# A change to a kernel

A Trainium2 kernel in Tile for eight cores. Each change is traced through the code before it is run; then its result is given, and at the end why.

## The inputs

From the reference program:

~~~python
D_MODEL = 1024
BATCH = 1
SEQ = 512
DEPTH = 1
HEAD_DIM = 64
N_Q_HEADS = D_MODEL // HEAD_DIM
N_KV_HEADS = N_Q_HEADS // 4
D_CONV = D_MODEL
CONV_WIDTH = 3
WINDOW = 128
BLOCK = 128
D_FF = ((8 * D_MODEL // 3 + 127) // 128) * 128
EPS = 1e-6
SPLITS = [D_CONV, D_CONV, D_CONV,
          N_Q_HEADS * HEAD_DIM, N_KV_HEADS * HEAD_DIM, N_KV_HEADS * HEAD_DIM,
          D_MODEL, D_MODEL]
D_IN = sum(SPLITS)
kernel_name = "hybrid_gated_conv_swa_encoder_block"
_drawn_inputs = setup_float32
def setup_float32(seed: int = 0) -> dict:
    key = jax.random.key(0)
    ks = jax.random.split(key, 16)
    nrm = jax.random.normal
    f32 = jnp.float32
    L, D = DEPTH, D_MODEL
    return {
        "x": nrm(ks[0], (BATCH, SEQ, D), f32),
        "c": nrm(ks[1], (BATCH, D), f32),
        "w_ada": nrm(ks[2], (L, D, 6 * D), f32) * (0.5 * D ** -0.5),
        "b_ada": nrm(ks[3], (L, 6 * D), f32) * 0.01,
        "norm1_gain": 1.0 + 0.02 * nrm(ks[4], (L, D), f32),
        "w_in": nrm(ks[5], (L, D, D_IN), f32) * D ** -0.5,
        "conv_w": nrm(ks[6], (L, CONV_WIDTH, D_CONV), f32) * CONV_WIDTH ** -0.5,
        "q_gain": 1.0 + 0.02 * nrm(ks[7], (L, HEAD_DIM), f32),
        "k_gain": 1.0 + 0.02 * nrm(ks[8], (L, HEAD_DIM), f32),
        "sink": 0.5 * nrm(ks[9], (L, N_Q_HEADS), f32),
        "w_o": nrm(ks[10], (L, D, D), f32) * D ** -0.5,
        "norm2_gain": 1.0 + 0.02 * nrm(ks[11], (L, D), f32),
        "w_up": nrm(ks[12], (L, D, 2 * D_FF), f32) * D ** -0.5,
        "ffn_conv_w": nrm(ks[13], (L, CONV_WIDTH, D_FF), f32) * CONV_WIDTH ** -0.5,
        "ffn_conv_b": 0.01 * nrm(ks[14], (L, D_FF), f32),
        "w_down": nrm(ks[15], (L, D_FF, D), f32) * D_FF ** -0.5,
    }
def setup_float32(seed=0):
    import zlib
    import numpy as np
    out = dict(_drawn_inputs(seed))
    spreads = {}
    factors = {'b_ada': 4.606,
     'norm1_gain': 7.692,
     'q_gain': 200.0,
     'k_gain': 200.0,
     'sink': 8.0,
     'norm2_gain': 64.0,
     'ffn_conv_b': 200.0}
    for name, (base, spread) in spreads.items():
        noise = np.random.default_rng([zlib.crc32(name.encode()), seed]).standard_normal(out[name].shape)
        drawn = base * np.exp(spread * noise) if base else spread * noise
        out[name] = __import__('jax').numpy.asarray(drawn.astype(out[name].dtype))
    for name, factor in factors.items():
        out[name] = (out[name] * factor).astype(out[name].dtype)
    return out
def setup_inputs():
    return {k: jnp.asarray(v).astype(jnp.bfloat16) for k, v in setup_float32(0).items()}
~~~

## The kernel

This version passes the check below.

~~~python
import numpy as np
import ml_dtypes
from concourse import mybir
import concourse.bass as bass
ALL = ("core_a", "core_b", "hbm")
def input_shard_spec():
    return {
        "c": (None, ALL),
        "w_ada": (None, ALL, None),
        "conv_w": (None, None, ALL),
        "sink": (None, ALL),
        "ffn_conv_w": (None, None, ALL),
        "ffn_conv_b": (None, ALL),
    }
def kernel(tc, ins, outs):
    nc = tc.nc
    bf = mybir.dt.bfloat16
    f32 = mybir.dt.float32
    A = mybir.AluOpType
    F = mybir.ActivationFunctionType
    EPS = 1e-6
    G8 = [list(range(8))]
    x, w_ada, w_in = ins["x"][0], ins["w_ada"][0], ins["w_in"][0]
    w_o, w_up, w_down = ins["w_o"][0], ins["w_up"][0], ins["w_down"][0]
    out = outs[0][0]
    q = np.arange(128)[:, None]
    j = np.arange(384)[None, :]
    dist = np.abs(q + 128 - j)
    nd = np.where(dist <= 128, -dist.astype(np.float32), np.float32(-1e32))
    sel = np.zeros((128, 128), np.float32)
    sel[0:64, 0:64] = sel[0:64, 64:128] = np.eye(64)
    cst_d = nc.inline_tensor(np.concatenate([np.eye(128, dtype=np.float32), sel, nd], 1).astype(ml_dtypes.bfloat16), name="cst")
    slopes = (2.0 ** (-8.0 * np.arange(1, 17) / 16)).astype(np.float32).reshape(8, 2)
    half = np.repeat([[1.0, 0.0], [0.0, 1.0]], 4, axis=0).astype(np.float32)
    sl_d = nc.inline_tensor(np.concatenate([slopes, half], 1), name="slopes")
    def after(inst, dep):
        tc.add_manual_dep(inst.ins, dep.ins.name,
                          mybir.DependencyInfo(mybir.DependencyClass.Sync, mybir.DependencyReason.DATA),
                          reason="keep the DMA queues free for the exchange")
    with tc.sbuf_pool(name="sb", bufs=1) as P, tc.psum_pool(name="ps", bufs=1) as PS, \
            tc.sbuf_pool(name="wk", bufs=2) as W:
        def bank(tag, shape=(128, 512), dt=f32):
            return PS.tile(list(shape), dt, name=tag, tag=tag, bufs={"mm": 3, "sc": 2, "pT": 1, "oT": 1, "sm": 1}[tag])
        xg = [P.tile([128, 8, 128], bf, name=f"xg{i}") for i in range(4)]
        mod1 = P.tile([128, 8, 16], f32, name="mod1")
        mod2 = P.tile([128, 8, 32], f32, name="mod2")
        zr = P.tile([128, 8, 128], bf, name="zr")
        hp = [P.tile([128, 8, 128], bf, name=f"hp{i}") for i in range(4)]
        sqr = P.tile([128, 8, 128], bf, name="sqr")
        actr = [P.tile([128, 8, 128], bf, name=f"actr{i}") for i in range(3)]
        fing = [P.tile([128, 8, 256], bf, name=f"fing{i}") for i in range(2)]
        bufs = xg + [mod1, mod2, zr, sqr] + hp + actr + fing
        with tc.collective(replica_groups=G8, sems=17, shared_outs=[b[:] for b in bufs]) as cc, \
                tc.manual_schedule():
            sem = iter(cc.sems)
            def send(dst, src, how, pattern):
                s = next(sem)
                inc = cc.remote_dma_broadcast_einops(dst[:], src, remote_sem=s, **{how: pattern})
                trig = cc.last_trigger
                cc.wait_inc(s, inc, acquire=[dst[:]])
                return trig
            ld = nc.sync.dma_start
            gd = nc.gpsimd.dma_start
            cT = P.tile([128, 1], bf, name="cT")
            prN = P.tile([24, 128], bf, name="prN")
            prQ = P.tile([8, 128], bf, name="prQ")
            prB = P.tile([64, 128], bf, name="prB")
            cst = P.tile([128, 640], bf, name="cst_sb")
            ident, sel2, negd = cst[:, 0:128], cst[0:64, 128:256], cst[:, 256:640]
            wada1 = P.tile([128, 2048], bf, name="wada1")
            xs = P.tile([64, 1024], bf, name="xs")
            SEC = {"q": 3072, "cc": 1024, "cu": 2048, "cb": 0, "ga": 4608, "gb": 5632}
            win = {}
            wkv = P.tile([128, 8, 2, 64], bf, name="w_kv")
            def load_win(nm):
                win[nm] = P.tile([128, 8, 128], bf, name="w_" + nm)
                return ld(out=win[nm][:], in_=w_in[:, bass.ds(pid * 128 + SEC[nm], 128)].rearrange("(k p) c -> p k c", p=128))
            sd = nc.scalar.dma_start
            nc.scalar.preload_act_table_set("natural_log_exp_and_others")
            sd(out=wada1[:, 0:1024], in_=w_ada[:, 0:1024])
            sd(out=cT[:], in_=ins["c"].rearrange("o p -> p o"))
            sd(out=cst[:, 0:256], in_=cst_d[:, 0:256])
            sd(out=prN[0:8, :], in_=ins["norm1_gain"][0].rearrange("(k p) -> k p", p=128))
            sd(out=prN[8:24, :], in_=ins["b_ada"][0, 0:2048].rearrange("(k p) -> k p", p=128))
            pid = nc.sync.partition_id()
            ld(out=xs[:], in_=x[bass.ds(pid * 64, 64), :])
            ld(out=wada1[:, 1024:2048], in_=w_ada[:, 1024:2048])
            load_win("q")
            kvo = (pid // 2) * 64
            for r in range(2):
                ld(out=wkv[:, :, r, :], in_=w_in[:, bass.ds(kvo + 4096 + 256 * r, 64)].rearrange("(k p) c -> p k c", p=128))
            nc.vector.memset(prB[:], 0.0)
            sinkb = P.tile([128, 2], bf, name="sinkb")
            slp = P.tile([128, 4], f32, name="slp")
            for i, nm in enumerate(("q_gain", "k_gain")):
                gd(out=prQ[i:i + 1, :].rearrange("p (h c) -> p h c", h=2), in_=ins[nm][0:1, :].unsqueeze(1).to_broadcast([1, 2, 64]))
            gd(out=prQ[2:5, :], in_=ins["conv_w"][0])
            gd(out=sinkb[:], in_=ins["sink"][0:1, :].to_broadcast([128, 2]))
            ld(out=slp[:], in_=sl_d[bass.ds(pid, 1), :].to_broadcast([128, 4]))
            ld(out=prB[0:8, :], in_=ins["norm2_gain"][0].rearrange("(k p) -> k p", p=128))
            ld(out=prB[32:64, :], in_=ins["b_ada"][0, 2048:6144].rearrange("(k p) -> k p", p=128))
            for jj in range(3):
                n = 128 if jj < 2 else 96
                ld(out=prB[12 + 3 * jj:15 + 3 * jj, 0:n], in_=ins["ffn_conv_w"][0, :, 128 * jj:128 * jj + n])
            ld(out=prB[21:23, :], in_=ins["ffn_conv_b"][0, 0:256].rearrange("(k p) -> k p", p=128))
            ld(out=prB[23:24, 0:96], in_=ins["ffn_conv_b"][0:1, 256:352])
            eps = P.tile([128, 1], f32, name="eps")
            nc.vector.memset(eps[:], EPS)
            ones = P.tile([128, 512], bf, name="ones")
            nc.vector.memset(ones[:], 1.0)
            oblk = P.tile([128, 128], bf, name="oblk")
            nc.vector.memset(oblk[:], 0.0)
            nc.vector.memset(oblk[0:64, 0:64], 1.0)
            nc.vector.memset(oblk[64:128, 64:128], 1.0)
            wps = bank("sm")
            for _ in range(7):
                nc.tensor.matmul(wps[:], lhsT=ones[:, 0:128], rhs=ones[:], start=True, stop=True)
            def warm(k, tag="sm"):
                wps = bank(tag)
                for _ in range(k):
                    nc.tensor.matmul(wps[:], lhsT=ones[:, 0:128], rhs=ones[:], start=True, stop=True)
            def matvec(wt, n, bada, name, tag="sc"):
                ps = bank(tag)
                for jj in range(n):
                    nc.tensor.matmul(ps[:, jj:jj + 1], lhsT=wt[:, jj * 128:(jj + 1) * 128], rhs=cact[:], start=True, stop=True)
                ms = P.tile([128, n], f32, name=name)
                return ms, nc.vector.scalar_tensor_tensor(ms[:], bada, 0.125, ps[:, 0:n], op0=A.mult, op1=A.add)
            ce = P.tile([128, 1], f32, name="ce")
            cact = P.tile([128, 1], bf, name="cact")
            nc.scalar.activation(ce[:], cT[:], F.Exp, scale=-1.0)
            nc.vector.tensor_scalar(ce[:], ce[:], 1.0, None, op0=A.add)
            nc.vector.reciprocal(ce[:], ce[:])
            nc.vector.tensor_tensor(cact[:], ce[:], cT[:], op=A.mult)
            sqs = P.tile([64, 1024], bf, name="sqs")
            ss = P.tile([64, 3], f32, name="ss")
            nc.scalar.activation(sqs[:, 0:512], xs[:, 0:512], F.Square, accum_out=ss[:, 0:1])
            nc.vector.tensor_tensor_reduce(sqs[:, 512:1024], xs[:, 512:1024], xs[:, 512:1024], 1.0 / 1024, EPS, A.mult, A.add, ss[:, 1:2])
            nc.scalar.activation(ss[:, 2:3], ss[:, 0:1], F.Ln, scale=1.0 / 1024, bias=ss[:, 1:2])
            nc.scalar.activation(ss[:, 2:3], ss[:, 2:3], F.Exp, scale=-0.5)
            warm(3)
            pn = bank("sc", (128, 32), bf)
            nc.tensor.transpose(pn[:, 0:24], prN[:], cst[0:24, 0:24])
            prNT = P.tile([128, 24], f32, name="prNT")
            nc.vector.tensor_copy(prNT[:], pn[:, 0:24])
            dgx = P.tile([64, 64], bf, name="dgx")
            nc.vector.tensor_scalar(dgx[:], cst[0:64, 0:64], ss[:, 2:3], None, op0=A.mult)
            ms1, ms1_op = matvec(wada1, 16, prNT[:, 8:24], "ms1")
            send(mod1, ms1[:], "repeat", "R p f -> S p R f")
            xl = P.tile([128, 4, 128], bf, name="xl")
            for i in range(4):
                tp = bank(("mm", "mm", "mm", "oT")[i], (128, 2, 64))
                for k in range(2):
                    nc.tensor.matmul(tp[:, k, :], lhsT=xs[:, (2 * i + k) * 128:(2 * i + k + 1) * 128], rhs=dgx[:], start=True, stop=True)
                if i % 2 == 0:
                    nc.vector.tensor_copy(xl[:, i, :], tp[:].rearrange("p k t -> p (k t)"))
                else:
                    xl_op = nc.scalar.copy(xl[:, i, :], tp[:].rearrange("p k t -> p (k t)"))
                send(xg[i], xl[:, i, :], "repeat", "R p f -> S p R f")
            warm(11)
            m1 = P.tile([128, 16], f32, name="m1")
            nc.vector.tensor_reduce(m1[:], mod1[:].rearrange("p r j -> p j r"), axis=mybir.AxisListType.X, op=A.add)
            a1 = P.tile([128, 8], f32, name="a1")
            nc.vector.scalar_tensor_tensor(a1[:], m1[:, 8:16], 1.0, prNT[:, 0:8], op0=A.add, op1=A.mult)
            hT = P.tile([128, 8, 512], bf, name="hT")
            for k in range(8):
                o = hT[:, k, :].rearrange("p (r t) -> p r t", r=8)
                i_ = xg[k // 2][:, :, (k % 2) * 64:(k % 2) * 64 + 64]
                if k % 2 == 1:
                    nc.scalar.activation(o, i_, F.Identity, scale=a1[:, k:k + 1], bias=m1[:, k:k + 1])
                else:
                    nc.vector.tensor_scalar(o, i_, a1[:, k:k + 1], m1[:, k:k + 1], op0=A.mult, op1=A.add)
            after(ld(out=cst[:, 256:640], in_=cst_d[:, 256:640]), xl_op)
            for nm in ("gb", "cc", "cu", "ga", "cb"):
                load_win(nm)
            chunks = []
            def ldq(out, in_, gate_op=None):
                d = ld(out=out, in_=in_)
                if len(chunks) > 2:
                    after(d, chunks[-3])
                if gate_op is not None:
                    after(d, gate_op)
                chunks.append(d)
            wada2 = P.tile([128, 4096], bf, name="wada2")
            for i in range(2):
                ldq(wada2[:, i * 2048:(i + 1) * 2048], w_ada[:, 2048 + i * 2048:4096 + i * 2048])
            half_c = (pid // 4) * 512
            xo = P.tile([128, 512], bf, name="xo")
            ldq(xo[:], x[bass.ds((pid % 4) * 128, 128), bass.ds(half_c, 512)])
            wo = P.tile([128, 8, 512], bf, name="wo")
            for i in range(2):
                ldq(wo[:, 4 * i:4 * i + 4, :], w_o[i * 512:(i + 1) * 512, bass.ds(half_c, 512)].rearrange("(k p) c -> p k c", p=128))
            wua = P.tile([128, 8, 352], bf, name="wua")
            wug = P.tile([128, 8, 352], bf, name="wug")
            for wt, o in ((wua, 0), (wug, 2816)):
                for i in range(2):
                    ldq(wt[:, 4 * i:4 * i + 4, :], w_up[i * 512:(i + 1) * 512, bass.ds(pid * 352 + o, 352)].rearrange("(k p) c -> p k c", p=128))
            wd = [P.tile([128, 8, 512], bf, name=f"wd{i}") for i in range(3)]
            wdv = w_down.rearrange("(r f) c -> f r c", r=8)
            def load_wd(i, gate_op=None):
                jj, r = i // 4, 2 * (i % 4)
                n = 128 if jj < 2 else 96
                ldq(wd[jj][:n, r:r + 2, :], wdv[jj * 128:jj * 128 + n, r:r + 2, bass.ds(half_c, 512)], gate_op)
            for i in range(6):
                load_wd(i)
            def proj_mm(ps, lhs, ks=range(8)):
                for k in ks:
                    nc.tensor.matmul(ps[:], lhsT=lhs(k), rhs=hT[:, k, :], start=(k == 0), stop=(k == 7))
            def wl(nm):
                return lambda k: win[nm][:, k, :]
            qps = bank("mm")
            kps = bank("mm")
            kvl = lambda k: wkv[:, k, :, :]
            ppq = bank("pT", (128, 32), bf)
            for i in range(4):
                ks = range(2 * i, 2 * i + 2)
                proj_mm(qps, wl("q"), ks)
                if i < 3:
                    proj_mm(kps, kvl, ks)
                if i == 2:
                    nc.tensor.transpose(ppq[:, 0:5], prQ[0:5, :], cst[0:5, 0:5])
            prQT = P.tile([128, 5], f32, name="prQT")
            nc.vector.tensor_copy(prQT[:], ppq[:, 0:5])
            cwf = prQT[:, 2:5]
            qkg = P.tile([128, 1], f32, name="qkg")
            nc.vector.scalar_tensor_tensor(qkg[:], prQT[:, 0:1], 0.125, prQT[:, 1:2], op0=A.mult, op1=A.mult)
            nsink = P.tile([128, 2], f32, name="nsink")
            nc.vector.tensor_scalar(nsink[:], sinkb[:], -1.0, None, op0=A.mult)
            bias = P.tile([128, 2, 384], f32, name="bias")
            for h in range(2):
                nc.vector.tensor_scalar(bias[:, h, :], negd, slp[:, h:h + 1], None, op0=A.mult)
            sbs = {}
            for n in range(3):
                w = 384 if n else 256
                sbs[n] = P.tile([128, 2, 385], f32, name=f"sbs{n}")
                nc.gpsimd.tensor_copy(sbs[n][:, :, w], nsink[:])
            sbs[3] = sbs[0]
            sqq = W.tile([128, 512], bf, name="sqt")
            nc.scalar.activation(sqq[:], qps[:], F.Square)
            proj_mm(kps, kvl, range(6, 8))
            qss = bank("sc")
            nc.tensor.matmul(qss[:], lhsT=oblk[:], rhs=sqq[:], start=True, stop=True)
            def rstd(pss):
                r = W.tile([128, 512], f32, name="rqk")
                nc.scalar.activation(r[:], pss[:], F.Ln, scale=1.0 / 64, bias=eps[:])
                nc.scalar.activation(r[:], r[:], F.Exp, scale=-0.5)
                return r
            rq = rstd(qss)
            kvs = P.tile([128, 512], bf, name="kvs")
            nc.vector.tensor_copy(kvs[:], kps[:])
            sqk = W.tile([128, 512], bf, name="sqt")
            nc.vector.tensor_tensor(sqk[0:64, :], kvs[0:64, :], kvs[0:64, :], op=A.mult)
            qn = P.tile([128, 512], bf, name="qn")
            nc.vector.scalar_tensor_tensor(qn[:], qps[:], qkg[:], rq[:], op0=A.mult, op1=A.mult)
            gbp = bank("mm")
            proj_mm(gbp, wl("gb"), range(0, 2))
            kss = bank("sc")
            nc.tensor.matmul(kss[:], lhsT=ones[0:64, 0:128], rhs=sqk[0:64, :], start=True, stop=True)
            proj_mm(gbp, wl("gb"), range(2, 4))
            kd = bank("sc")
            nc.tensor.matmul(kd[:], lhsT=sel2, rhs=kvs[0:64, :], start=True, stop=True)
            vps = bank("pT", (128, 4, 64), bf)
            for t in range(4):
                nc.tensor.transpose(vps[:, t, :], kvs[64:128, t * 128:(t + 1) * 128], cst[64:128, 64:128])
            proj_mm(gbp, wl("gb"), range(4, 8))
            rk = rstd(kss)
            nc.scalar.preload_act_table(F.Tanh)
            vt = P.tile([128, 4, 64], bf, name="vt")
            nc.vector.tensor_copy(vt[:], vps[:])
            kn = P.tile([128, 512], bf, name="kn")
            nc.vector.tensor_tensor(kn[:], kd[:], rk[:], op=A.mult)
            st = {}
            def scores(n):
                k0, k1 = max(0, n - 1), min(3, n + 1)
                nk = k1 - k0 + 1
                w = nk * 128
                off = (k0 - (n - 1)) * 128
                m = W.tile([128, 2], f32, name="m")
                den = W.tile([128, 2], f32, name="den")
                p = W.tile([128, 2, 386], bf, name="p")
                for h in range(2):
                    sc = bank("sc")
                    nc.tensor.matmul(sc[:, 0:w], lhsT=qn[64 * h:64 * h + 64, n * 128:(n + 1) * 128],
                                     rhs=kn[64 * h:64 * h + 64, k0 * 128:k0 * 128 + w], start=True, stop=True)
                    nc.vector.tensor_tensor_reduce(sbs[n][:, h, 0:w], sc[:, 0:w], bias[:, h, off:off + w], -1.0,
                                                   nsink[:, h:h + 1], A.add, A.min, m[:, h:h + 1])
                st[n] = (k0, nk, p, den, m)
            def exps(n):
                k0, nk, p, den, m = st[n]
                w = nk * 128
                for h in range(2):
                    nc.scalar.activation(p[:, h, 0:w + 1], sbs[n][:, h, 0:w + 1], F.Exp, scale=-1.0, bias=m[:, h:h + 1], accum_out=den[:, h:h + 1])
            def pscale(n):
                k0, nk, p, den, m = st[n]
                nc.vector.reciprocal(den[:], den[:])
                for h in range(2):
                    nc.vector.tensor_scalar(p[:, h, 0:nk * 128], p[:, h, 0:nk * 128], den[:, h:h + 1], None, op0=A.mult)
            def ptrans(n):
                k0, nk, p, den, m = st[n]
                pT = bank("pT", (128, 2, 3, 128), bf)
                pTs = W.tile([128, 2, 3, 128], bf, name="pTs")
                for h in range(2):
                    for kb in range(nk):
                        nc.tensor.transpose(pT[:, h, kb, :], p[:, h, kb * 128:(kb + 1) * 128], ident)
                st[n] = (k0, nk, pTs, pT)
            def pcopy(n):
                k0, nk, pTs, pT = st[n]
                nc.scalar.copy(pTs[:, :, 0:nk, :], pT[:, :, 0:nk, :])
            z = P.tile([128, 2, 512], bf, name="z")
            z1 = P.tile([128, 512], f32, name="z1")
            z2 = P.tile([128, 512], f32, name="z2")
            tb = P.tile([128, 512], f32, name="tb")
            def pv(n):
                k0, nk, pTs, _ = st[n]
                oT = bank("oT", (128, 128))
                for h in range(2):
                    for kb in range(nk):
                        nc.tensor.matmul(oT[64 * h:64 * h + 64, :], lhsT=vt[:, k0 + kb, :],
                                         rhs=pTs[:, h, kb, :], start=(kb == 0), stop=(kb == nk - 1))
                st[n] = oT
            def gate(n):
                sl = slice(n * 128, (n + 1) * 128)
                nc.vector.scalar_tensor_tensor(z2[:, sl], tb[:, sl], 1.0, st[n][:], op0=A.add, op1=A.mult)
            nc.scalar.activation(tb[:], gbp[:], F.Tanh, scale=0.5)
            ccp, cup, gap, cbp = bank("mm"), None, None, None
            proj_mm(ccp, wl("cc"), range(0, 2))
            ppb = bank("sm", (128, 64), bf)
            nc.tensor.transpose(ppb[:], prB[:], cst[0:64, 0:64])
            scores(0)
            exps(0)
            prBT = P.tile([128, 64], f32, name="prBT")
            nc.vector.tensor_copy(prBT[:], ppb[:])
            g2n = P.tile([128, 4], f32, name="g2n")
            nc.vector.tensor_scalar(g2n[:], prBT[:, 0:4], slp[:, 2:3], None, op0=A.mult)
            nc.vector.scalar_tensor_tensor(g2n[:], prBT[:, 4:8], slp[:, 3:4], g2n[:], op0=A.mult, op1=A.add)
            fcw = lambda n, tap, jj: prBT[0:n, 12 + 3 * jj + tap:13 + 3 * jj + tap]
            fcb = lambda n, jj: prBT[0:n, 21 + jj:22 + jj]
            proj_mm(ccp, wl("cc"), range(2, 6))
            scores(1)
            exps(1)
            proj_mm(ccp, wl("cc"), range(6, 8))
            pscale(0)
            cup = bank("mm")
            proj_mm(cup, wl("cu"), range(0, 3))
            scores(2)
            ptrans(0)
            pcopy(0)
            exps(2)
            ccs = P.tile([128, 512], f32, name="ccs")
            nc.scalar.copy(ccs[:], ccp[:])
            proj_mm(cup, wl("cu"), range(3, 6))
            pscale(1)
            pv(0)
            scores(3)
            proj_mm(cup, wl("cu"), range(6, 8))
            ptrans(1)
            pcopy(1)
            exps(3)
            gate(0)
            pscale(2)
            ms2, _ = matvec(wada2, 32, prBT[:, 32:64], "ms2", "sm")
            t_m2 = send(mod2, ms2[:], "repeat", "R p f -> S p R f")
            xop = bank("sm", (128, 4, 128), bf)
            for k in range(4):
                nc.tensor.transpose(xop[:, k, :], xo[:, k * 128:(k + 1) * 128], ident)
            xoT = P.tile([128, 4, 128], f32, name="xoT", tag="w_q")
            nc.scalar.copy(xoT[:], xop[:])
            gap = bank("mm")
            proj_mm(gap, wl("ga"), range(0, 3))
            pv(1)
            ptrans(2)
            u = P.tile([128, 512], f32, name="u")
            nc.vector.tensor_tensor(u[:], cup[:], ccs[:], op=A.mult)
            cv = P.tile([128, 512], f32, name="cv")
            nc.scalar.activation(cv[:], u[:], F.Copy, scale=cwf[:, 1:2])
            pcopy(2)
            gate(1)
            pscale(3)
            proj_mm(gap, wl("ga"), range(3, 8))
            pv(2)
            ptrans(3)
            nc.vector.scalar_tensor_tensor(cv[:, 1:512], u[:, 0:511], cwf[:, 0:1], cv[:, 1:512], op0=A.mult, op1=A.add)
            nc.vector.scalar_tensor_tensor(cv[:, 0:511], u[:, 1:512], cwf[:, 2:3], cv[:, 0:511], op0=A.mult, op1=A.add)
            gate(2)
            ta = P.tile([128, 512], f32, name="ta")
            nc.scalar.activation(ta[:], gap[:], F.Tanh, scale=0.5)
            pcopy(3)
            wv_ = P.tile([128, 512], f32, name="wv_", tag="ccs")
            nc.vector.scalar_tensor_tensor(wv_[:], ta[:], 1.0, cv[:], op0=A.add, op1=A.mult)
            cbs = []
            zsl = (slice(0, 256), slice(256, 416), slice(416, 512))
            for i in range(3):
                cbp = bank("mm", (128, zsl[i].stop - zsl[i].start))
                for k in range(8):
                    nc.tensor.matmul(cbp[:], lhsT=win["cb"][:, k, :], rhs=hT[:, k, zsl[i]], start=(k == 0), stop=(k == 7))
                    if i == 0 and k == 5:
                        pv(3)
                        gate(3)
                cbs.append(cbp)
            warm(4)
            m2t = P.tile([128, 32], f32, name="m2t")
            nc.vector.tensor_reduce(m2t[:], mod2[:].rearrange("p r j -> p j r"), axis=mybir.AxisListType.X, op=A.add)
            m2 = m2t[:]
            sh2 = P.tile([128, 8], bf, name="sh2")
            nc.vector.tensor_copy(sh2[:], m2[:, 8:16])
            for i in range(3):
                sl = zsl[i]
                nc.vector.tensor_tensor(z1[:, sl], cbs[i][:], wv_[:, sl], op=A.mult)
                nc.vector.tensor_tensor(z[:, 0, sl], z1[:, sl], z2[:, sl], op=A.add)
                if i < 2:
                    nc.scalar.copy(z[:, 1, sl], z[:, 0, sl])
                else:
                    nc.vector.tensor_copy(z[:, 1, sl], z[:, 0, sl])
            t_z = send(zr, z[:].rearrange("p d (g t) -> p (d g) t", g=4), "rearrange", "R p S t -> S p R t")
            nc.scalar.preload_act_table_set("natural_log_exp_and_others")
            m2h = m2.rearrange("p (s h b) -> p s h b", s=4, h=2)
            mo = P.tile([128, 4, 4], f32, name="mo")
            nc.vector.tensor_scalar(mo[:], m2h[:, :, 0, :], slp[:, 2:3], None, op0=A.mult)
            nc.vector.scalar_tensor_tensor(mo[:], m2h[:, :, 1, :], slp[:, 3:4], mo[:], op0=A.mult, op1=A.add)
            g1h = P.tile([128, 4], f32, name="g1h")
            nc.vector.tensor_scalar(g1h[:], mo[:, 0, :], 0.5, None, op0=A.mult)
            a2 = P.tile([128, 4], f32, name="a2")
            nc.vector.scalar_tensor_tensor(a2[:], mo[:, 2, :], 1.0, g2n[:], op0=A.add, op1=A.mult)
            g1a = P.tile([128, 4], f32, name="g1a")
            nc.vector.tensor_tensor(g1a[:], g1h[:], a2[:], op=A.mult)
            xoa = P.tile([128, 4, 128], f32, name="xoa", tag="w_kv")
            nc.gpsimd.tensor_tensor(xoa[:], xoT[:], a2[:].unsqueeze(2).to_broadcast([128, 4, 128]), op=A.mult)
            NB = [128, 128, 96]
            shp = bank("sm")
            for gi, wt in ((0, wua), (1, wug)):
                for jj in range(3):
                    n = NB[jj]
                    for k in range(8):
                        nc.tensor.matmul(shp[0:n, gi * 3 + jj:gi * 3 + jj + 1], lhsT=wt[:, k, jj * 128:jj * 128 + n], rhs=sh2[:, k:k + 1],
                                         start=(k == 0), stop=(k == 7))
            x1 = P.tile([128, 4, 128], f32, name="x1", tag="w_gb")
            sq1 = P.tile([128, 4, 128], f32, name="sq1")
            sqb = P.tile([128, 128], bf, name="sqb")
            yps = []
            for b in range(4):
                yp = bank(("mm", "mm", "mm", "pT")[b], (128, 128))
                for r in range(8):
                    nc.tensor.matmul(yp[:], lhsT=wo[:, r, b * 128:(b + 1) * 128], rhs=zr[:, r, :], start=(r == 0), stop=(r == 7))
                hs = P.tile([128, 128], bf, name=f"hs{b}")
                nc.vector.scalar_tensor_tensor(hs[:], yp[:], g1a[:, b:b + 1], xoa[:, b, :], op0=A.mult, op1=A.add)
                send(hp[b], hs[:], "repeat", "R p t -> S p R t")
                nc.vector.scalar_tensor_tensor(x1[:, b, :], yp[:], g1h[:, b:b + 1], xoT[:, b, :], op0=A.mult, op1=A.add)
                nc.scalar.activation(sq1[:, b, :], x1[:, b, :], F.Square)
                if b > 1:
                    nc.vector.tensor_tensor(sq1[:, 0, :], sq1[:, 0, :], sq1[:, b - 1, :], op=A.add)
            nc.vector.tensor_tensor(sqb[:], sq1[:, 0, :], sq1[:, 3, :], op=A.add)
            t_sq = send(sqr, sqb[:], "repeat", "R p t -> S p R t")
            for i in range(6, 12):
                load_wd(i, t_sq)
            shb = P.tile([128, 6], f32, name="shb")
            for c0, c1, n in ((0, 2, 128), (2, 3, 96), (3, 5, 128), (5, 6, 96)):
                nc.vector.tensor_copy(shb[0:n, c0:c1], shp[0:n, c0:c1])
            bt = P.tile([128, 3], f32, name="bt")
            am = [P.tile([128, 514], f32 if jj else bf, name=f"am{jj}", ) for jj in range(3)]
            dg = P.tile([128, 3, 128], bf, name="dg")
            for tap in range(3):
                nc.gpsimd.tensor_scalar(dg[:, tap, :], ident, fcw(128, tap, 0), None, op0=A.mult)
            for jj in range(3):
                n = NB[jj]
                nc.vector.tensor_tensor(bt[0:n, jj:jj + 1], fcw(n, 0, jj), fcw(n, 1, jj), op=A.add)
                nc.vector.tensor_tensor(bt[0:n, jj:jj + 1], bt[0:n, jj:jj + 1], fcw(n, 2, jj), op=A.add)
                nc.vector.tensor_tensor(bt[0:n, jj:jj + 1], bt[0:n, jj:jj + 1], shb[0:n, jj:jj + 1], op=A.mult)
                nc.vector.tensor_tensor(bt[0:n, jj:jj + 1], bt[0:n, jj:jj + 1], fcb(n, jj), op=A.add)
                nc.vector.tensor_scalar(am[jj][0:n, 0:1], shb[0:n, jj:jj + 1], -1.0, None, op0=A.mult)
                nc.vector.tensor_scalar(am[jj][0:n, 513:514], shb[0:n, jj:jj + 1], -1.0, None, op0=A.mult)
            NB = [128, 128, 96]
            KS = (0, 4, 1, 5, 2, 6, 3, 7)
            def up_mm(ps, wt, jj, ks):
                n = NB[jj]
                for k in ks:
                    nc.tensor.matmul(ps[0:n, :], lhsT=wt[:, k, jj * 128:jj * 128 + n], rhs=hp[k % 4][:, 4 * (k // 4):4 * (k // 4) + 4, :],
                                     start=(k == KS[0]), stop=(k == KS[-1]))
            r2f = P.tile([128, 512], f32, name="r2f")
            gl, at = {}, {}
            def a_mul(ps, jj):
                n = NB[jj]
                nc.vector.tensor_tensor(am[jj][0:n, 1:513], ps[0:n, :], r2f[0:n, :], op=A.mult)
            ats, t2s = {}, {}
            def a_tap(jj, dve=False):
                n = NB[jj]
                ats[jj] = P.tile([128, 512], f32, name=f"at{jj}", tag=("z1", "z2", "ta")[jj])
                t2s[jj] = P.tile([128, 512], f32, name=f"t2{jj}", tag=("w_cc", "w_cu", "w_ga")[jj])
                nc.scalar.activation(ats[jj][0:n, :], am[jj][0:n, 1:513], F.Identity, scale=fcw(n, 1, jj), bias=bt[0:n, jj:jj + 1])
                if dve:
                    nc.vector.scalar_tensor_tensor(ats[jj][0:n, :], am[jj][0:n, 2:514], fcw(n, 2, jj), ats[jj][0:n, :], op0=A.mult, op1=A.add)
                    return
                nc.scalar.activation(t2s[jj][0:n, :], am[jj][0:n, 2:514], F.Copy, scale=fcw(n, 2, jj))
                nc.gpsimd.tensor_tensor(ats[jj][0:n, :], ats[jj][0:n, :], t2s[jj][0:n, :], op=A.add)
            def a_gelu(jj):
                n = NB[jj]
                nc.vector.scalar_tensor_tensor(ats[jj][0:n, :], am[jj][0:n, 0:512], fcw(n, 0, jj), ats[jj][0:n, :], op0=A.mult, op1=A.add)
                gl[jj] = P.tile([128, 512], f32, name=f"gl{jj}", tag=("u", "cv", "tb")[jj])
                nc.scalar.activation(gl[jj][0:n, :], ats[jj][0:n, :], F.Gelu_apprx_tanh)
            act = [P.tile([128, 2, 512], bf, name=f"act{i}") for i in range(3)]
            nc.gpsimd.memset(act[2][96:128, :, :], 0.0)
            def g_post(ps, jj):
                n = NB[jj]
                gm = W.tile([128, 512], f32, name="gm", tag="rqk")
                nc.vector.tensor_tensor(gm[0:n, :], ps[0:n, :], r2f[0:n, :], op=A.mult)
                for i in range(2):
                    sl = slice(i * 256, i * 256 + 256)
                    nc.vector.scalar_tensor_tensor(act[jj][0:n, 0, sl], gm[0:n, sl], shb[0:n, 3 + jj:4 + jj], gl[jj][0:n, sl], op0=A.add, op1=A.mult)
                    nc.scalar.copy(act[jj][0:n, 1, sl], act[jj][0:n, 0, sl])
                return send(actr[jj], act[jj][:].rearrange("p d (g t) -> p (d g) t", g=4), "rearrange", "R p S t -> S p R t")
            ap = [bank("mm") for _ in range(3)]
            for i in range(4):
                for jj in range(3):
                    up_mm(ap[jj], wua, jj, KS[2 * i:2 * i + 2])
                if i == 1:
                    ssp = bank("oT")
                    for d in range(2):
                        nc.tensor.matmul(ssp[:], lhsT=ones[:, 0:128], rhs=sqr[:, 4 * d:4 * d + 4, :], start=(d == 0), stop=(d == 1))
                    nc.scalar.activation(r2f[:], ssp[:], F.Ln, scale=1.0 / 1024, bias=eps[:])
                    nc.scalar.activation(r2f[:], r2f[:], F.Exp, scale=-0.5)
                    nc.scalar.preload_act_table(F.Gelu_apprx_tanh)
            g0, g1 = bank("sc"), bank("sc")
            up_mm(g0, wug, 0, KS[0:5])
            a_mul(ap[0], 0)
            cps = bank("oT")
            for tap in range(3):
                nc.tensor.matmul(cps[:], lhsT=dg[:, tap, :], rhs=am[0][:, tap:tap + 512], start=(tap == 0), stop=(tap == 2))
            a_mul(ap[1], 1)
            a_tap(1)
            gl[0] = P.tile([128, 512], f32, name="gl0", tag="u")
            nc.scalar.activation(gl[0][:], cps[:], F.Gelu_apprx_tanh, bias=bt[:, 0:1])
            up_mm(g0, wug, 0, KS[5:8])
            up_mm(g1, wug, 1, KS)
            a_mul(ap[2], 2)
            a_tap(2)
            g_post(g0, 0)
            a_gelu(1)
            g_post(g1, 1)
            a_gelu(2)
            g2p = bank("mm")
            up_mm(g2p, wug, 2, KS)
            g_post(g2p, 2)
            x2 = P.tile([128, 4, 128], bf, name="x2")
            dps = [bank(tag, (128, 128)) for tag in ("mm", "mm", "oT", "sm")]
            def down(jj, b):
                n = NB[jj]
                for r in range(8):
                    nc.tensor.matmul(dps[b][:], lhsT=wd[jj][0:n, r, b * 128:(b + 1) * 128], rhs=actr[jj][0:n, r, :],
                                     start=(jj == 0 and r == 0), stop=(jj == 2 and r == 7))
                if jj == 2:
                    nc.vector.scalar_tensor_tensor(x2[:, b, :], dps[b][:], mo[:, 3, b:b + 1], x1[:, b, :], op0=A.mult, op1=A.add)
            def finish(i):
                fp = bank("pT", (128, 2, 128), bf)
                for b in range(2):
                    nc.tensor.transpose(fp[:, b, :], x2[:, 2 * i + b, :], ident)
                fin = P.tile([128, 256], bf, name=f"fin{i}")
                nc.vector.tensor_copy(fin[:], fp[:].rearrange("p i c -> p (i c)"))
                send(fing[i], fin[:], "repeat", "R p f -> S p R f")
                for d in range(2):
                    c0 = d * 512 + i * 256
                    ld(out=out[:, c0:c0 + 256].rearrange("(g t) c -> t g c", g=4), in_=fing[i][:, 4 * d:4 * d + 4, :])
            for jj in range(2):
                for b in range(4):
                    down(jj, b)
            for b in range(3):
                down(2, b)
            finish(0)
            down(2, 3)
            finish(1)
~~~

## The check

Each version is built for the chip and then run in the instruction-level simulator with its race detector on. The run must end, and the outputs must be finite and agree with the reference within bounds. A version can fail by a data race, a semaphore race, a deadlock, NaN or inf, wrong values, a read of memory that it has not written, or a refusal by the build. The simulator fills memory that was never written with NaN and refuses most reads of bytes that still belong to an earlier tile. Tile gives a tile its slot at its first write; tiles of one tag take their slots in the order in which the code first writes them, while other ready work may be reordered; a deadlock over slots is found when the kernel is built.

## Change 1, to the kernel above

~~~diff
--- before.py
+++ after.py
@@ -2,6 +2,9 @@
 import ml_dtypes
 from concourse import mybir
 import concourse.bass as bass
+from concourse.libnrt import PhysicalAddress
+from concourse.replica_groups import logical_to_physical_core_id
+from concourse.kernels.custom_comms.operand import get_peer_info
 ALL = ("core_a", "core_b", "hbm")
 def input_shard_spec():
     return {
@@ -59,6 +62,19 @@
                 trig = cc.last_trigger
                 cc.wait_inc(s, inc, acquire=[dst[:]])
                 return trig
+            def peer(arm, rank):
+                phys = logical_to_physical_core_id(arm.logical - arm.logical % 8 + rank, arm.node_id_4)
+                return PhysicalAddress.from_phys(phys, node_id=arm.node_id_4)
+            def send_to_0(dst, src):
+                s = next(sem)
+                for arm in tc.SwitchCoreId([mybir.EngineType.Pool], n=128):
+                    rank = arm.logical % 8
+                    to = get_peer_info(arm.pa, peer(arm, 0))
+                    cc.remote_dma(dst[:, rank, :], src, remote_sem=s, pid=to.peer_pid, routing_id=to.peer_routing_id,
+                                  dma_engine_mask=to.peer_dma_mask)
+                    if rank == 0:
+                        inc = sum(get_peer_info(peer(arm, r), arm.pa).peer_dma_mask.bit_count() for r in range(8))
+                        cc.wait_inc(s, inc, acquire=[dst[:]])
             ld = nc.sync.dma_start
             gd = nc.gpsimd.dma_start
             cT = P.tile([128, 1], bf, name="cT")
@@ -553,7 +569,7 @@
                     nc.tensor.transpose(fp[:, b, :], x2[:, 2 * i + b, :], ident)
                 fin = P.tile([128, 256], bf, name=f"fin{i}")
                 nc.vector.tensor_copy(fin[:], fp[:].rearrange("p i c -> p (i c)"))
-                send(fing[i], fin[:], "repeat", "R p f -> S p R f")
+                send_to_0(fing[i], fin[:])
                 for d in range(2):
                     c0 = d * 512 + i * 256
                     ld(out=out[:, c0:c0 + 256].rearrange("(g t) c -> t g c", g=4), in_=fing[i][:, 4 * d:4 * d + 4, :])
~~~

### Trace

**Step 1. The diff, hunk by hunk.**
- Hunk 1 adds three imports: `PhysicalAddress`, `logical_to_physical_core_id`, `get_peer_info`.
- Hunk 2 adds `peer(arm, rank)`, an address helper, and `send_to_0(dst, src)`. The latter takes one semaphore, switches on core id on Pool with `n=128`, issues one `cc.remote_dma` per arm into `dst[:, rank, :]`, and calls `cc.wait_inc` only under `if rank == 0:`.
- Hunk 3, in `finish(i)`, replaces the broadcast of `fin` into `fing[i]` by `send_to_0(fing[i], fin[:])`. The two `ld(out=out[...], in_=fing[i][...])` per call stay. No PSUM bank, pool tag or tile shape changes.

**Step 2. Semaphore supply.** Does the iterator over `sems=17` still suffice? The sends are `mod1` 1, `xg` 4, `mod2` 1, `zr` 1, `hp` 4, `sqr` 1, `actr` 3, `fing` 2, in all 17. `send_to_0` calls `next(sem)` once, outside the arm loop, so every arm of one call shares one semaphore. Call 0 takes the 16th and call 1 the 17th. The count closes at `s = next(sem)`.

**Step 3. Shapes and slots of the transfer.** `fing[i]` is `[128, 8, 256]` bf16, and `dst[:, rank, :]` is `[128, 256]`. `fin` is `[128, 256]` bf16, so source and destination agree with no cast. By hand: rank 0 writes bytes 0 to 511 of each partition of core 0's buffer, rank 3 writes 1536 to 2047, rank 7 writes 3584 to 4095. The eight writes are disjoint and fill the tile's 4096 bytes per partition. No two senders touch the same bytes.

**Step 4. Addressing.** `peer(arm, 0)` computes `arm.logical - arm.logical % 8 + 0`. For logical 0 that is 0; for 5 it is 0; for 7 it is 0; for 13 it is 8. All members of one group of eight name the group's first core. For rank 0 the target is itself. Whether `get_peer_info` accepts a self pair is settled in lines not printed here, and so are the fields `peer_pid`, `peer_routing_id` and `peer_dma_mask`. Those definitions decide whether the new calls build; the printed lines show no contradiction.

**Step 5. Does rank 0 wait for the full count?** The senders use the mask `get_peer_info(arm.pa, peer(arm, 0)).peer_dma_mask`. The receiver sums `get_peer_info(peer(arm, r), arm.pa).peer_dma_mask.bit_count()` for r = 0..7. In the rank 0 arm, `arm.pa` is core 0 and `peer(arm, r)` is the sender, so each term has the same pair in the same order as that sender's own call. If each engine in the mask adds one, the sum is the full total. The Trainium skill's page on DMA bandwidth and descriptors says that only the full completion count shows that all data has landed, and that a partial count does not tell which bytes have. Rank 0's wait is for the full sum and acquires `dst[:]`, so its readers are ordered behind all eight arrivals. The unit of increment inside `remote_dma` is not printed.

**Step 6. Do two calls confuse each other on rank 0?** Call 0 and call 1 use different semaphores and different tiles, `fing[0]` and `fing[1]`. A fast core's second send cannot meet the first wait. No mixing is possible.

**Step 7. The source side.** `fin` is written by `nc.vector.tensor_copy(fin[:], ...)` and read by the DMA in each arm. Its name is `fin{i}` in a pool with `bufs=1`, so the two calls use separate tiles and nothing later rewrites either. A write-after-read on `fin` cannot occur.

**Step 8. Who writes `fing[i]` on cores 1 to 7?** In the old code the pattern `"R p f -> S p R f"` with `repeat` delivers every core's `fin` to every core, so all eight slots exist everywhere. In the new code each destination is `peer(arm, 0)`. On core 1, `fing[0]` is the target of nothing: core 0's arm sends to core 0, core 1's arm sends to core 0, and core 7's arm sends to core 0. The printed kernel mentions `fing` in four places: the tile list, `shared_outs`, this send, and the final `ld`. There is no memset and no other writer. So on cores 1 to 7 all 4096 bytes per partition of both tiles are unwritten.

**Step 9. Is the read guarded by rank?** The lines after the send are
`for d in range(2):` and `ld(out=out[:, c0:c0 + 256].rearrange("(g t) c -> t g c", g=4), in_=fing[i][:, 4 * d:4 * d + 4, :])`.
They stand outside `send_to_0` and outside its `SwitchCoreId`, which covers Pool only; `ld` is `nc.sync.dma_start`. So SP on every core issues them. On core 4, `finish(0)`, d = 0 reads slots 0..3 into columns 0..255, and d = 1 reads slots 4..7 into 512..767. `finish(1)` does 256..511 and 768..1023. All 1024 columns of `out` on core 4 come from bytes that nobody wrote.

**Step 10. Could earlier contents make those bytes look valid?** `fing0` and `fing1` have their own names in a `bufs=1` pool, no other tile carries those tags, and they are entered as shared outputs for the whole collective. No earlier tile lends them data. By the stated rule such memory holds NaN.

**Step 11. Is there a hang on cores 1 to 7?** Their arms contain no `wait_inc`, so Pool waits for no increment there. That also means there is no acquire behind which SP could be held until data comes, and no data will come. The missing wait avoids a deadlock and leaves the read bare. Core 0 waits on eight senders, each of which issues its DMA in its own arm, with no dependence on core 0's wait. No cycle shows.

**Step 12. Does the check look at cores 1 to 7?** The selection of the core whose `out` is compared is not printed. The kernel keeps a full `out` store on each core, and the read itself is a fault in its own right where the simulator tracks it. Only a check that looks at core 0 alone, together with a simulator that lets a copy of NaN pass on the others, would accept this.

**Step 13. Weighing.** The certain fault on every schedule is the SP read of `fing[0]`, then `fing[1]`, on seven cores whose tiles have no writer. It is met at the first `ld` in `finish(0)`. It may be reported as a read of unwritten memory or through the NaN that it copies to `out`. A build refusal over the new names or the one-armed wait is possible but not shown. The forecast is a failure by the read of never-written memory, with NaN in `out` as its near twin.

Verdict before the run: it reads memory that it has not written, or goes out of bounds (chance of passing: 25 in 100).

### Result

The version read memory that it had not written, or went out of bounds.

~~~text
concourse.bass_interp.WorkerFailure: Worker process crashed during simulation: 2 (exit code 1), 3 (exit code 1), 4 (exit code 1), 5 (exit code 1), 6 (exit code 1), 7 (exit code 1), 8 (exit code 1)
Worker 2 raised RuntimeError: Attempt to read data for sbuf tensor fing0_118 (id: 21) accessed memory that's uninitialized
(The other workers' errors are in this exception's `raised`, and on stderr.)
~~~

## Trying a fix

Steps 8 and 9 found it: worker 2's message names `fing0_118`, the unguarded `ld` source; likely workers 2 to 8, unlike 1, are ranks 1 to 7. The stores, for `fing[1]` too, belong in the rank 0 arm behind its `wait_inc`, issued from Pool, which that switch covers.

~~~diff
--- before.py
+++ after.py
@@ -66,5 +66,5 @@
                 phys = logical_to_physical_core_id(arm.logical - arm.logical % 8 + rank, arm.node_id_4)
                 return PhysicalAddress.from_phys(phys, node_id=arm.node_id_4)
-            def send_to_0(dst, src):
+            def send_to_0(dst, src, i):
                 s = next(sem)
                 for arm in tc.SwitchCoreId([mybir.EngineType.Pool], n=128):
@@ -76,4 +76,7 @@
                         inc = sum(get_peer_info(peer(arm, r), arm.pa).peer_dma_mask.bit_count() for r in range(8))
                         cc.wait_inc(s, inc, acquire=[dst[:]])
+                        for d in range(2):
+                            c0 = d * 512 + i * 256
+                            gd(out=out[:, c0:c0 + 256].rearrange("(g t) c -> t g c", g=4), in_=dst[:, 4 * d:4 * d + 4, :])
             ld = nc.sync.dma_start
             gd = nc.gpsimd.dma_start
@@ -570,8 +573,5 @@
                 fin = P.tile([128, 256], bf, name=f"fin{i}")
                 nc.vector.tensor_copy(fin[:], fp[:].rearrange("p i c -> p (i c)"))
-                send_to_0(fing[i], fin[:])
-                for d in range(2):
-                    c0 = d * 512 + i * 256
-                    ld(out=out[:, c0:c0 + 256].rearrange("(g t) c -> t g c", g=4), in_=fing[i][:, 4 * d:4 * d + 4, :])
+                send_to_0(fing[i], fin[:], i)
             for jj in range(2):
                 for b in range(4):
~~~

Only rank 0 now reads `fing[i]`, and each read waits for its arm's whole count, so no core reads an unwritten tile. Pool on rank 0 waits after its own send, and no peer depends on that wait, so no cycle arises. Two risks remain: the check may compare `out` on ranks 1 to 7, which no longer store it, and plain DMAs inside a Pool arm are new here. Passing is somewhat more likely than not. Chance of passing: 62 in 100.

The patched version passed the check.

The run confirms that with both stores in the rank 0 arm no read of an unwritten tile remains; the patched version was not run on a chip. The patch cures the fault. It gives up `out` on ranks 1 to 7, and on rank 0 Pool's second send now stands behind the first stores' wait. A rank 0 switch on SP around the `ld` lines is another place to mend, which was not run. That workers 2 to 8 are ranks 1 to 7 remains a guess.

## Why change 1 failed

The check's rule that memory never written may as a rule not be read decides the case. Before the change, `send(fing[i], fin[:], "repeat", "R p f -> S p R f")` filled all eight slots on every core and so protected the two `ld` lines. After the change only core 0's tiles are a destination, so on the seven other cores `fing[0]` and `fing[1]` have no writer. The `ld` lines there still wait for the largest count over the arms, but the join's padding supplies that count and no data, so the wait ends and the read meets unwritten bytes.

On a chip (not run) the seven other cores would copy stale SBUF bytes into their `out`, while core 0's path is unaffected.

The trace in hindsight. Steps 8 and 9 decided it and hold. Step 11 is false in "there is no acquire behind which SP could be held until data comes": the `ld` stands after the join, so it waits for the largest count over the arms, and the join pads the other arms up to it. For the same reason its "leaves the read bare" is false: the read has a wait, and what it lacks is a writer. The conclusion that no hang follows stands. The counts of 17 semaphores, 4096 bytes and 1024 columns recount correctly.

Steps 4 and 5 rested on the unprinted `get_peer_info` and increment unit; the run got past the build, and the pass of the patched version indicates that core 0's count is met. Step 12's doubt is likely settled: the patched version stores `out` on rank 0 alone and passes, so the other cores' `out` is likely not compared. Step 13's NaN twin does not show in the printed message; the read itself was refused.

To carry over. When a broadcast to all cores becomes a send to one core, check every later read of the destination that all cores still execute, and find who writes those bytes on the cores that no longer receive.
